# A change to a kernel

A Trainium2 kernel in Tile. Each change is traced through the code before it is run; then its result is given, and at the end why.

## The inputs

From the reference program:

~~~python
D_MODEL = 1024
BATCH = 1
SEQ = 512
DEPTH = 2
GRID_W = 64
CTX_LEN = 256
D_FF = 2752
N_MOD = 9
EPS = 1e-6
D_FOURIER = D_MODEL // 2
FOURIER_CH = 128
FOURIER_GROUPS = D_FOURIER // FOURIER_CH
D_SGU = D_MODEL // 2
SGU_CH = 128
SGU_GROUPS = D_SGU // SGU_CH
CHUNK = 128
HEAD_DIM = 128
N_HEADS = D_MODEL // HEAD_DIM
N_KV_HEADS = 2
GROUP = N_HEADS // N_KV_HEADS
ROPE_AXIS_DIM = HEAD_DIM // 2
ROPE_THETA = 10000.0
Q_BLOCK = 128
kernel_name = "hybrid_fnet_gmlp_gqa_dit_prefix"
_drawn_inputs = setup_inputs
def setup_inputs(seed: int = 0) -> dict:
    key = jax.random.key(seed)
    ks = jax.random.split(key, 24)
    n_even = (DEPTH + 1) // 2
    n_odd = DEPTH // 2
    def nrm(k, shape, fan_in, s=1.0):
        return s * jax.random.normal(k, shape, jnp.float32) * (fan_in ** -0.5)
    def gain(k, shape):
        return 1.0 + 0.05 * jax.random.normal(k, shape, jnp.float32)
    return {
        "x": jax.random.normal(ks[0], (BATCH, SEQ, D_MODEL), jnp.float32),
        "c": jax.random.normal(ks[1], (BATCH, D_MODEL), jnp.float32),
        "ctx": jax.random.normal(ks[2], (BATCH, CTX_LEN, D_MODEL), jnp.float32),
        "c_ctx": jax.random.normal(ks[3], (D_MODEL,), jnp.float32),
        "w_mod": nrm(ks[4], (DEPTH, D_MODEL, N_MOD * D_MODEL), D_MODEL, 0.5),
        "b_mod": 0.02 * jax.random.normal(ks[5], (DEPTH, N_MOD * D_MODEL), jnp.float32),
        "g_ffn1": gain(ks[6], (DEPTH, D_MODEL)),
        "w_ffn1_gu": nrm(ks[7], (DEPTH, D_MODEL, 2 * D_FF), D_MODEL),
        "w_ffn1_down": nrm(ks[8], (DEPTH, D_FF, D_MODEL), D_FF),
        "g_mix": gain(ks[9], (DEPTH, D_MODEL)),
        "g_ffn2": gain(ks[10], (DEPTH, D_MODEL)),
        "w_ffn2_gu": nrm(ks[11], (DEPTH, D_MODEL, 2 * D_FF), D_MODEL),
        "w_ffn2_down": nrm(ks[12], (DEPTH, D_FF, D_MODEL), D_FF),
        "g_final": gain(ks[13], (D_MODEL,)),
        "w_in_ab": nrm(ks[14], (n_even, D_MODEL, D_FOURIER + 2 * D_SGU), D_MODEL),
        "g_v": gain(ks[15], (n_even, SGU_GROUPS, SGU_CH)),
        "w_s": nrm(ks[16], (n_even, SGU_GROUPS, CHUNK, CHUNK), CHUNK, 0.5),
        "b_s": 1.0 + 0.02 * jax.random.normal(ks[17], (n_even, SGU_GROUPS, CHUNK), jnp.float32),
        "w_out_ab": nrm(ks[18], (n_even, D_FOURIER + D_SGU, D_MODEL), D_FOURIER + D_SGU),
        "w_qkv": nrm(ks[19], (n_odd, D_MODEL, (N_HEADS + 2 * N_KV_HEADS) * HEAD_DIM), D_MODEL),
        "g_q": gain(ks[20], (n_odd, HEAD_DIM)),
        "g_k": gain(ks[21], (n_odd, HEAD_DIM)),
        "w_o": nrm(ks[22], (n_odd, N_HEADS * HEAD_DIM, D_MODEL), N_HEADS * HEAD_DIM),
    }
def setup_inputs(seed=0):
    import zlib
    import numpy as np
    out = dict(_drawn_inputs(seed))
    spreads = {}
    factors = {'ctx': 5.036,
     'g_ffn1': 5.199,
     'g_mix': 4.412,
     'g_ffn2': 5.621,
     'g_v': 8.0,
     'b_s': 8.0,
     'g_q': 8.0,
     'g_k': 8.0}
    for name, (base, spread) in spreads.items():
        noise = np.random.default_rng([zlib.crc32(name.encode()), seed]).standard_normal(out[name].shape)
        drawn = base * np.exp(spread * noise) if base else spread * noise
        out[name] = __import__('jax').numpy.asarray(drawn.astype(out[name].dtype))
    for name, factor in factors.items():
        out[name] = (out[name] * factor).astype(out[name].dtype)
    return out
~~~

## The kernel

This version passes the check below. Parts that the changes do not touch are left out, as marked.

~~~python
from contextlib import ExitStack
import concourse.bass as bass
import concourse.tile as tile
from concourse import mybir
from concourse._compat import with_exitstack
F32 = mybir.dt.float32
F32R = mybir.dt.float32r
AF = mybir.ActivationFunctionType
ALU = mybir.AluOpType
AX = mybir.AxisListType
P = 128
D = 1024
NK = D // P
SEQ = 512
CTX = 256
TOK = SEQ + CTX
DEPTH = 2
D_FF = 2752
NF = 22
HALF = 64
N_MOD = 9
EPS = 1e-6
HEADS = 8
ATT_SCALE = P ** -0.5
# ... lines 25 to 37 stand in the diff
    work = ctx.enter_context(tc.tile_pool(name="work", bufs=2))
    psA = ctx.enter_context(tc.tile_pool(name="psA", bufs=2, space=PSUM))
    psB = ctx.enter_context(tc.tile_pool(name="psB", bufs=3, space=PSUM))
    psM = ctx.enter_context(tc.tile_pool(name="psM", bufs=1, space=PSUM))
    def slot(dt=F32, nm="S"):
        return acts.tile([P, TOK], dt, name=nm, tag="S")
    def load_const(nm):
        t = const.tile(list(a[nm].shape), F32, name=nm)
# ... lines 46 to 72 stand in the diff
        return (hi[:, :kn * n].rearrange("p (k n) -> p k n", n=n), lo[:, :kn * n].rearrange("p (k n) -> p k n", n=n))
    def mm3(out, st, mv, first, last):
# ... lines 75 to 94 stand in the diff
        acc = [work.tile([P, 512], F32, name="macc", tag=f"macc{v}", bufs=1) for v in vecs]
        for q in range(4):
            raw = mraw.tile([P, 2, 512], F32, name="mraw", tag="mraw")
            nc.sync.dma_start(out=raw, in_=a["wmod"][l, cb, q])
            for v, ac in zip(vecs, acc):
# ... lines 100 to 111 stand in the diff
            nc.vector.tensor_reduce(out=red[:, i * 16:i * 16 + 16], in_=tr.rearrange("p (b i) -> p b i", i=32), op=ALU.add, axis=AX.X)
        n = 16 * len(vecs)
        nc.tensor.matmul(out=ps[:, :n], lhsT=sel, rhs=red[:, :n], start=True, stop=True)
        for i, v in enumerate(vecs):
            pv = ps[:, i * 16:i * 16 + 16].rearrange("p (t j) -> p t j", j=4)
            for j in range(4):
                r = slice(32 * j, 32 * j + 32)
                nc.vector.tensor_tensor(out=mods[l][v][r, cb * 4:cb * 4 + 4], in0=pv[r, :, j], in1=bmod[r, l, cb * 4:cb * 4 + 4], op=ALU.add)
        yield
    class Background:
        def __init__(self):
            self.todo = []
        def add(self, l, cbs, vecs):
# ... lines 125 to 143 stand in the diff
        return t
    def rstd_newton(out, ms, r0, u):
        nc.scalar.activation(r0, ms, AF.Abs_reciprocal_sqrt, bias=eps)
        nc.vector.scalar_tensor_tensor(out=u, in0=r0, scalar=-0.5, in1=r0, op0=ALU.mult, op1=ALU.mult)
        nc.vector.scalar_tensor_tensor(out=u, in0=ms, scalar=EPS, in1=u, op0=ALU.add, op1=ALU.mult)
        nc.vector.scalar_tensor_tensor(out=out, in0=u, scalar=1.5, in1=r0, op0=ALU.add, op1=ALU.mult)
# ... lines 150 to 157 stand in the diff
                nc.scalar.activation(self.sum[:, :self.w], src, AF.Square)
            else:
                sq = work.tile([P, 512], F32, name="sq", tag="sq")
                nc.scalar.activation(sq[:, :self.w], src, AF.Square)
                nc.vector.tensor_tensor(out=self.sum[:, :self.w], in0=self.sum[:, :self.w], in1=sq[:, :self.w], op=ALU.add)
            self.n += 1
        def rstd(self):
            w = self.w
            ps = psM.tile([P, 512], F32, name="psM", tag="M")
            nc.tensor.matmul(out=ps[:, :w], lhsT=ones, rhs=self.sum[:, :w], start=True, stop=True)
            r = work.tile([P, 512], F32, name="rstd", tag="rstd", bufs=1)
# ... lines 169 to 210 stand in the diff
                            mm3(gp, (whi[:, k], wlo[:, k]), cut(h[k], c0, w), k == 0, k == NK - 1)
                        gsrc, usrc = gp[HALF:P], gp[0:HALF]
# ... lines 213 to 274 stand in the diff
        nc.sync.dma_start(out=t, in_=a[nm].partition_broadcast(P))
        return t
# ... lines 277 to 306 stand in the diff
            rstd_newton(rs, ss, r0, u0)
            for g in range(2):
                hd = pr * 2 + g
                for t in range(6):
                    vt = vg[g][:, t * P:(t + 1) * P]
                    nc.vector.scalar_tensor_tensor(out=vt, in0=vt, scalar=rs[:, t * 2 + g:t * 2 + g + 1], in1=gv[:, hd * P:(hd + 1) * P], op0=ALU.mult, op1=ALU.mult)
                vhi, vlo = slot(F32R, "vhi"), slot(F32R, "vlo")
                split(vhi, vlo, vg[g])
                pa = psA.tile([P, 1024], F32, name="psA", tag="A")
# ... lines 316 to 341 stand in the diff
                cnx[cs, half] = [table(f"cnx{cs}{half}_{part}", 2 * FSYM, "S") for part in ("hi", "lo")]
        for g in range(4):
            cshi = [slot(F32R, "cshi") for _ in range(2)]
            cslo = [slot(F32R, "cslo") for _ in range(2)]
            for tp in range(3):
                pb = psB.tile([P, 512], F32, name="psB", tag="B")
                for tt in range(2):
                    t = tp * 2 + tt
                    mm3(pb[:, tt * 256:tt * 256 + 256], cut(aT[g], t * P, P), (ccs[0][:, :256], ccs[1][:, :256]), True, True)
                pv = pb.rearrange("p (t s c) -> p t s c", t=2, s=2)
# ... lines 352 to 355 left out
            pa = psA.tile([P, 1024], F32, name="psA", tag="A")
            for s in range(2):
                for t in range(4):
                    tb = cnx[s, t // 2]
                    b0 = (t % 2) * FSYM
                    mm3(pa[:, s * 512:s * 512 + FSYM], (cshi[s][:, t * P:(t + 1) * P], cslo[s][:, t * P:(t + 1) * P]),
                        (tb[0][:, b0:b0 + FSYM], tb[1][:, b0:b0 + FSYM]), t == 0, t == 3)
            pb = psB.tile([P, 512], F32, name="psB", tag="B")
            for i in range(4):
                t, s = divmod(i, 2)
# ... lines 366 to 374 stand in the diff
            split(feats[g][0][:, 512:], feats[g][1][:, 512:], pb[:, :256])
# ... lines 376 to 384 stand in the diff
            for i, nm in enumerate(("cos", "sin")):
                nc.sync.dma_start(out=t[:, i], in_=a["r" + nm])
                rope[z + nm] = t[:, i]
        for z, g in (("q", gq), ("k", gk)):
            c_, s_ = rope[z + "cos"], rope[z + "sin"]
            nc.vector.tensor_tensor(out=c_, in0=c_, in1=g[:, None, :].to_broadcast([P, 4, P]), op=ALU.mult)
            sv = s_.rearrange("p t (x y i) -> p t x y i", x=2, y=2)
            gvw = g.rearrange("p (x y i) -> p x y i", x=2, y=2)
            for y in range(2):
                for x in range(2):
# ... lines 395 to 401 stand in the diff
            for y in range(2):
                nc.vector.tensor_tensor(out=tv[:, :, y], in0=sv[:, :, 1 - y], in1=sn[:, :, y], op=ALU.mult)
            nc.vector.tensor_tensor(out=dst, in0=src, in1=c_.rearrange("p t c -> p (t c)"), op=ALU.mult)
            nc.vector.tensor_tensor(out=dst, in0=dst, in1=tmp, op=ALU.add)
        wk = load_weight(a["wqkv"][0], NK, 256)
        kn = [slot(F32, "kn") for _ in range(2)]
        ss = work.tile([P, 12], F32, name="vss", tag="vss", bufs=1)
# ... lines 409 to 435 stand in the diff
            for t in range(4, 6):
                nc.vector.scalar_tensor_tensor(out=kr[:, t * P:(t + 1) * P], in0=kn[g][:, t * P:(t + 1) * P], scalar=rs[:, g * 6 + t:g * 6 + t + 1],
                                               in1=gk, op0=ALU.mult, op1=ALU.mult)
            pa = psA.tile([P, 1024], F32, name="psA", tag="A")
            for t in range(6):
                nc.tensor.transpose(pa[:, t * P:(t + 1) * P], kr[:, t * P:(t + 1) * P], ident)
            kt = (slot(F32R, "kThi"), slot(F32R, "kTlo"))
# ... lines 443 to 472 stand in the diff
        for hd in range(HEADS):
            kv = hd // 4
            qs = (slot(F32R, "qhi"), slot(F32R, "qlo"))
            split(qs[0][:, :512], qs[1][:, :512], qT[hd][:, :512])
            of = (slot(F32R, "ohi"), slot(F32R, "olo"))
            for half in range(2):
                pthi = wsplit.tile([P, 2048], F32R, name="pthi", tag="whi")
# ... lines 480 to 483 left out
                for tt in range(2):
                    t = half * 2 + tt
                    pa = psA.tile([P, 1024], F32, name="psA", tag="A")
                    for c0, w in (X, C):
                        mm3(pa[:, c0:c0 + w], cut(qs, t * P, P), cut(kT[kv], c0, w), True, True)
                    st = work.tile([P, 4], F32, name="st", tag="st", bufs=4)
# ... lines 490 to 492 left out
                    pt = slot(F32, "pt")
# ... lines 494 to 496 left out
                    pts.append(pt)
                for kp in range(3):
                    pb = psB.tile([P, 512], F32, name="psB", tag="B")
                    for kk in range(2):
                        for tt in range(2):
                            k = kp * 2 + kk
# ... lines 503 to 572 stand in the diff
    import numpy as np
    def parts(t):
        t = np.asarray(t, np.float64)
        bits = t.astype(np.float32).view(np.uint32).astype(np.uint64)
        bits = ((bits + 0x7FF + ((bits >> 12) & 1)) >> 12) << 12
        hi = bits.astype(np.uint32).view(np.float32)
# ... lines 579 to 596 left out
    row = (tok // 64).astype(np.float32)[:, None] * inv.astype(np.float32)
# ... lines 598 to 601 left out
    out["rcos"], out["rsin"] = lay(np.cos(ang)), lay(np.sin(ang) * sgn)
    out["ident"] = np.eye(P, dtype=np.float32)
    out["sel4"] = (k[:, None] % 32 == k[None] % 32).astype(np.float32)
    return out
def layout(i):
    import numpy as np
# ... lines 608 to 614 stand in the diff
    o["wmod"] = i["w_mod"].reshape(DEPTH, 4, 2, P, 18, 512).transpose(0, 4, 1, 3, 2, 5)
    gu = np.stack([i["w_ffn1_gu"], i["w_ffn2_gu"]], 1).reshape(DEPTH * 2, NK, P, 2, D_FF)
    full = (NF - 1) * P
    o["wgu"] = gu[..., :full].reshape(DEPTH * 2, NK, P, 2, NF - 1, P).transpose(0, 4, 2, 1, 3, 5).reshape(DEPTH * 2, NF - 1, P, NK, 256)
    o["wgut"] = gu[:, :, :, ::-1, full:].transpose(0, 2, 1, 3, 4).reshape(DEPTH * 2, P, NK, P)
    dn = np.stack([i["w_ffn1_down"], i["w_ffn2_down"]], 1).reshape(DEPTH * 2, D_FF, D)
    dn = np.concatenate([dn, np.zeros((DEPTH * 2, NF * P - D_FF, D), np.float32)], 1)
    o["wdn"] = dn.reshape(DEPTH * 2, NF, P, 4, 256).transpose(0, 3, 2, 1, 4)
    tiles = lambda w: w.reshape(NK, P, -1, 256).transpose(2, 1, 0, 3)
    o["win"] = tiles(i["w_in_ab"][0])[[4, 5, 2, 3, 0, 1]]
    o["wout"] = tiles(i["w_out_ab"][0])
    o["wqkv"] = tiles(i["w_qkv"][0])[[4, 5, 0, 1, 2, 3]]
    o["wo"] = tiles(i["w_o"][0])
# ... lines 628 to 634 left out
def kernel(**inputs):
# ... lines 636 to 640 left out
    aps = {n: nc.dram_tensor(n, v.shape, mybir.dt.from_np(v.dtype), kind="ExternalInput").ap() for n, v in arrays.items()}
    aps["outT"] = nc.dram_tensor("outT", (D, SEQ), F32, kind="ExternalOutput").ap()
# ... lines 643 to 646 left out
~~~

## The check

Each version is built for the chip and then run in the instruction-level simulator with its race detector on. The run must end, and the outputs must be finite and agree with the reference within bounds. A version can fail by a data race, a semaphore race, a deadlock, NaN or inf, wrong values, a read of memory that it has not written, or a refusal by the build. The simulator fills memory that was never written with NaN and refuses most reads of bytes that still belong to an earlier tile. Tile gives a tile its slot at its first write; tiles of one tag take their slots in the order in which the code first writes them, while other ready work may be reordered; a deadlock over slots is found when the kernel is built.

## Change 1, to the kernel above

~~~diff
--- before.py
+++ after.py
@@ -25,13 +25,17 @@
 FSYM = 258
 CHUNKS = [(0, 6), (6, 12), (12, 18), (18, 22)]
 X = (0, SEQ)
+LATER = 300
+WSTEP = 1024
+XA = (0, SEQ // 2)
+XB = (SEQ // 2, SEQ // 2)
 C = (SEQ, CTX)
 @with_exitstack
 def net(ctx: ExitStack, tc: tile.TileContext, a: dict, upto: int = 99):
     nc = tc.nc
     PSUM = bass.MemoryType.PSUM
     const = ctx.enter_context(tc.tile_pool(name="const", bufs=1))
-    acts = ctx.enter_context(tc.tile_pool(name="acts", bufs=32))
+    acts = ctx.enter_context(tc.tile_pool(name="acts", bufs=34))
     wraw = ctx.enter_context(tc.tile_pool(name="wraw", bufs=2))
     wsplit = ctx.enter_context(tc.tile_pool(name="wsplit", bufs=2))
     mraw = ctx.enter_context(tc.tile_pool(name="mraw", bufs=3))
@@ -46,27 +50,25 @@
         nc.sync.dma_start(out=t, in_=a[nm])
         return t
     sc = load_const("cvec")
+    ident = load_const("ident")
     xs = [const.tile([P, TOK], F32, name=f"x{d}") for d in range(NK)]
-    for d in range(NK):
-        nc.sync.dma_start(out=xs[d], in_=a["xT"][d])
-    bmod = load_const("bmod")
-    gn = load_const("gnorm")
-    sel = load_const("sel4")
     ones = const.tile([P, P], F32, name="ones")
     nc.vector.memset(ones, 1.0 / D)
     eps = const.tile([P, 1], F32, name="eps")
     nc.vector.memset(eps, EPS)
     nc.scalar.activation(sc, sc, AF.Silu)
     mods = [[const.tile([P, N_MOD * NK], F32, name=f"mod{l}{v}") for v in range(2)] for l in range(DEPTH)]
+    def f32(t):
+        return t.bitcast(F32)
     def split(hi, lo, src):
         nc.scalar.copy(hi, src)
-        nc.vector.tensor_tensor(out=lo, in0=src, in1=hi.bitcast(F32), op=ALU.subtract)
+        nc.vector.tensor_tensor(out=lo, in0=src, in1=f32(hi), op=ALU.subtract)
     def load_weight(src, kn, n):
         raw = wraw.tile([P, 2048], F32, name="raw", tag="raw")
         hi = wsplit.tile([P, 2048], F32R, name="whi", tag="whi")
         lo = wsplit.tile([P, 2048], F32R, name="wlo", tag="wlo")
         nc.sync.dma_start(out=raw[:, :kn * n].rearrange("p (k n) -> p k n", n=n), in_=src)
-        step = max(1, 1024 // n) * n
+        step = max(1, WSTEP // n) * n
         for s in range(0, kn * n, step):
             e = min(kn * n, s + step)
             split(hi[:, s:e], lo[:, s:e], raw[:, s:e])
@@ -75,20 +77,21 @@
         nc.tensor.matmul(out=out, lhsT=st[0], rhs=mv[0], start=first, stop=False)
         nc.tensor.matmul(out=out, lhsT=st[0], rhs=mv[1], start=False, stop=False)
         nc.tensor.matmul(out=out, lhsT=st[1], rhs=mv[0], start=False, stop=last)
-    def mod_block_pe(l, cb):
-        raws = []
-        for q in range(4):
-            raw = mraw.tile([P, 2, 512], F32, name="mraw", tag="mraw")
-            nc.sync.dma_start(out=raw, in_=a["wmod"][l, cb, q])
-            raws.append(raw)
-        ps = psM.tile([P, 512], F32, name="psM", tag="M")
-        for q in range(4):
-            for kk in range(2):
-                for t in range(4):
-                    k = q * 2 + kk
-                    nc.tensor.matmul(out=ps[:, 2 * t:2 * t + 2], lhsT=raws[q][:, kk, t * P:(t + 1) * P], rhs=sc[:, :, k],
-                                     start=(k == 0 and t == 0), stop=(k == 7), skip_group_check=True)
-        pv = ps[:, 0:8].rearrange("p (t v) -> p t v", v=2)
+    def mod_load(l, cb):
+        raws = [slot(F32, "mraw0") for _ in range(NK)]
+        for k in range(NK):
+            nc.sync.dma_start(out=raws[k][:, :512], in_=a["wmod"][l, cb, k // 2][:, k % 2])
+        return raws
+    def mod_block_pe(l, cb, raws):
+        ps = psB.tile([P, 512], F32, name="psB", tag="B")
+        for k in range(NK):
+            nc.tensor.matmul(out=ps[0:2], lhsT=sc[:, k], rhs=raws[k][:, :512], start=k == 0, stop=k == NK - 1)
+        row = work.tile([P, 512], F32, name="mrow", tag="sq")
+        nc.scalar.copy(row[0:2], ps[0:2])
+        pt = psM.tile([P, 512], F32, name="psM", tag="M")
+        for t in range(4):
+            nc.tensor.transpose(pt[:, 2 * t:2 * t + 2], row[0:2, t * P:(t + 1) * P], ident[0:2, 0:2])
+        pv = pt[:, 0:8].rearrange("p (t v) -> p t v", v=2)
         for v in range(2):
             nc.vector.tensor_tensor(out=mods[l][v][:, cb * 4:cb * 4 + 4], in0=pv[:, :, v], in1=bmod[:, l, cb * 4:cb * 4 + 4], op=ALU.add)
     def mod_block(l, cb, vecs):
@@ -100,12 +103,12 @@
                 for kk in range(2):
                     k = q * 2 + kk
                     if k == 0:
-                        nc.vector.tensor_scalar(out=ac, in0=raw[:, kk], scalar1=sc[:, v, k:k + 1], scalar2=None, op0=ALU.mult)
+                        nc.vector.tensor_scalar(out=ac, in0=raw[:, kk], scalar1=sc[:, k, v:v + 1], scalar2=None, op0=ALU.mult)
                     else:
-                        nc.vector.scalar_tensor_tensor(out=ac, in0=raw[:, kk], scalar=sc[:, v, k:k + 1], in1=ac, op0=ALU.mult, op1=ALU.add)
+                        nc.vector.scalar_tensor_tensor(out=ac, in0=raw[:, kk], scalar=sc[:, k, v:v + 1], in1=ac, op0=ALU.mult, op1=ALU.add)
             yield
         ps = psM.tile([P, 512], F32, name="psM", tag="M")
-        red = work.tile([P, 32], F32, name="mred", tag="mred")
+        red = work.tile([P, 32], F32, name="mred", tag="mred", bufs=1)
         for i, (v, ac) in enumerate(zip(vecs, acc)):
             tr = work.tile([P, 512], F32, name="mtr", tag="sq")
             nc.vector.transpose(tr, ac)
@@ -125,19 +128,24 @@
             for cb in cbs:
                 self.todo.append(mod_block(l, cb, vecs))
         def step(self, n=1):
-            while n and self.todo:
-                try:
-                    next(self.todo[0])
-                    n -= 1
-                except StopIteration:
-                    self.todo.pop(0)
+            with tc.high_priority(offset=-LATER):
+                while n and self.todo:
+                    try:
+                        next(self.todo[0])
+                        n -= 1
+                    except StopIteration:
+                        self.todo.pop(0)
         def drain(self):
             self.step(10 ** 6)
     bg = Background()
-    def norm_scale(l, v, gi, m):
-        t = const.tile([P, NK], F32, name=f"gs{l}{v}{gi}")
-        nc.vector.scalar_tensor_tensor(out=t, in0=mods[l][v][:, m * 8:m * 8 + 8], scalar=1.0, in1=gn[:, gi], op0=ALU.add, op1=ALU.mult)
-        return t
+    scales = {}
+    def norm_scale(l, v, gi, m, d0=0, d1=NK):
+        key = (l, v, gi)
+        if key not in scales:
+            scales[key] = const.tile([P, NK], F32, name=f"gs{l}{v}{gi}")
+        nc.vector.scalar_tensor_tensor(out=scales[key][:, d0:d1], in0=mods[l][v][:, m * 8 + d0:m * 8 + d1], scalar=1.0, in1=gn[:, gi, d0:d1],
+                                       op0=ALU.add, op1=ALU.mult)
+        return scales[key]
     def half_gate(l, v, m):
         t = const.tile([P, NK], F32, name=f"hg{l}{v}{m}")
         nc.vector.tensor_scalar(out=t, in0=mods[l][v][:, m * 8:m * 8 + 8], scalar1=0.5, scalar2=None, op0=ALU.mult)
@@ -150,8 +158,9 @@
     class Norm:
         def __init__(self, cols):
             self.c0, self.w = cols
-            self.sum = work.tile([P, self.w], F32, name="ssum", tag=f"ssum{self.c0}", bufs=1)
+            self.sum = work.tile([P, 512 if self.c0 == 0 else 256], F32, name="ssum", tag="ssumA" if self.c0 == 0 else "ssumB", bufs=1)
             self.n = 0
+            self.r = None
         def add(self, d):
             src = xs[d][:, self.c0:self.c0 + self.w]
             if self.n == 0:
@@ -169,42 +178,50 @@
             r0 = work.tile([P, 512], F32, name="sq", tag="sq")
             rstd_newton(r[:, :w], ps[:, :w], r0[:, :w], self.sum[:, :w])
             return r
-    def normalise(norm, h, gs, shift):
+    def normalise(norm, h, gs, shift, d0=0, d1=NK):
         c0, w = norm.c0, norm.w
-        r = norm.rstd()
-        for d in range(NK):
-            t = work.tile([P, 512], F32, name="ht", tag="ht")
-            nc.vector.tensor_tensor(out=t[:, :w], in0=xs[d][:, c0:c0 + w], in1=r[:, :w], op=ALU.mult)
-            nc.scalar.activation(t[:, :w], t[:, :w], AF.Identity, scale=gs[:, d:d + 1], bias=shift[:, d:d + 1])
-            split(h[d][0][:, c0:c0 + w], h[d][1][:, c0:c0 + w], t[:, :w])
+        if norm.r is None:
+            norm.r = norm.rstd()
+        for d in range(d0, d1):
+            hi, lo = cut(h[d], c0, w)
+            t = slot(F32, "t")[:, :w]
+            nc.vector.tensor_tensor(out=t, in0=xs[d][:, c0:c0 + w], in1=norm.r[:, :w], op=ALU.mult)
+            nc.scalar.activation(t, t, AF.Identity, scale=gs[:, d:d + 1], bias=shift[:, d:d + 1])
+            split(hi, lo, t)
     def new_h():
         return [(slot(F32R, "hhi"), slot(F32R, "hlo")) for _ in range(NK)]
     def cut(pair, c0, w):
         return (pair[0][:, c0:c0 + w], pair[1][:, c0:c0 + w])
-    def ffn(l, which, h, groups, hgs, norms, bg_steps):
+    def ffn(l, which, h, groups, hgs, bg_steps, first=None, last=None, norms=None, done=None, pre=None):
         i = l * 2 + which
+        first, last = first or groups, last or groups
         for f0, f1 in CHUNKS:
             gt = {}
             for f in range(f0, f1):
                 full = f < NF - 1
-                if full:
+                if f == 0 and pre:
+                    whi, wlo = pre
+                elif full:
                     whi, wlo = load_weight(a["wgu"][i, f], NK, 256)
                 else:
                     whi, wlo = load_weight(a["wgut"][i], NK, P)
-                tail = 0 if full else HALF
                 rows = P if full else HALF
-                gf = work.tile([P, TOK], F32, name="gf", tag="gf")
-                for c0, w in groups:
-                    if c0 == 0:
+                gf = slot(F32, "gf")
+                fgroups = first if f == 0 else groups
+                for c0, w in fgroups:
+                    if c0 < SEQ:
                         ps = psA.tile([P, 1024], F32, name="psA", tag="A")
                         gp, up = ps[:, 0:w], ps[:, 512:512 + w]
                     else:
                         ps = psB.tile([P, 512], F32, name="psB", tag="B")
                         gp, up = ps[:, 0:w], ps[:, 256:256 + w]
                     if full:
-                        for o, cs in ((gp, slice(0, P)), (up, slice(P, 256))):
-                            for k in range(NK):
-                                mm3(o, (whi[:, k, cs], wlo[:, k, cs]), cut(h[k], c0, w), k == 0, k == NK - 1)
+                        order = [(o, k) for o in range(2) for k in range(NK)]
+                        if f == 0 and c0 < SEQ:
+                            order = [(o, k) for k in range(NK) for o in range(2)]
+                        for o, k in order:
+                            cs = slice(o * P, o * P + P)
+                            mm3((gp, up)[o], (whi[:, k, cs], wlo[:, k, cs]), cut(h[k], c0, w), k == 0, k == NK - 1)
                         gsrc, usrc = gp, up
                     else:
                         for k in range(NK):
@@ -213,62 +230,94 @@
                     gv = gf[:rows, c0:c0 + w]
                     nc.scalar.activation(gv, gsrc, AF.Silu)
                     nc.vector.tensor_tensor(out=gv, in0=usrc, in1=gv, op=ALU.mult)
+                wd = groups[-1][0] + groups[-1][1]
                 ghi, glo = slot(F32R, "ghi"), slot(F32R, "glo")
-                wd = groups[-1][0] + groups[-1][1]
                 split(ghi[:rows, :wd], glo[:rows, :wd], gf[:rows, :wd])
                 gt[f] = (ghi[:rows], glo[:rows])
                 bg.step(bg_steps)
-            lastc = f1 == NF
-            for dp in range(4):
-                whi, wlo = load_weight(a["wdn"][i, dp, :, f0:f1], f1 - f0, 256)
-                pa = psA.tile([P, 1024], F32, name="psA", tag="A")
-                for gi, (c0, w) in enumerate(groups):
-                    for dd in range(2):
-                        d = dp * 2 + dd
-                        cs = slice(dd * P, dd * P + P)
-                        if c0 == 0:
-                            o = pa[:, dd * 512:dd * 512 + w]
-                        else:
-                            if dd == 0:
-                                pb = psB.tile([P, 512], F32, name="psB", tag="B")
-                            o = pb[:, dd * 256:dd * 256 + w]
-                        for f in range(f0, f1):
-                            r = P if f < NF - 1 else HALF
-                            mm3(o, (whi[:r, f - f0, cs], wlo[:r, f - f0, cs]), cut(gt[f], c0, w), f == f0, f == f1 - 1)
-                        xv = xs[d][:, c0:c0 + w]
-                        nc.vector.scalar_tensor_tensor(out=xv, in0=o, scalar=hgs[gi][:, d:d + 1], in1=xv, op0=ALU.mult, op1=ALU.add)
-                        if lastc:
-                            norms[gi].add(d)
-    def out_proj(wname, feats, groups, gates, norms):
-        for dp in range(4):
-            whi, wlo = load_weight(a[wname][dp], NK, 256)
-            pa = psA.tile([P, 1024], F32, name="psA", tag="A")
-            for gi, (c0, w) in enumerate(groups):
-                for dd in range(2):
-                    d = dp * 2 + dd
-                    cs = slice(dd * P, dd * P + P)
-                    if c0 == 0:
-                        o = pa[:, dd * 512:dd * 512 + w]
-                    else:
-                        if dd == 0:
-                            pb = psB.tile([P, 512], F32, name="psB", tag="B")
-                        o = pb[:, dd * 256:dd * 256 + w]
-                    for k in range(NK):
-                        mm3(o, (whi[:, k, cs], wlo[:, k, cs]), cut(feats[k], c0, w), k == 0, k == NK - 1)
-                    xv = xs[d][:, c0:c0 + w]
-                    nc.vector.scalar_tensor_tensor(out=xv, in0=o, scalar=gates[gi][:, d:d + 1], in1=xv, op0=ALU.mult, op1=ALU.add)
-                    norms[gi].add(d)
-    def proj_T(w, h, cs, evac):
-        for c0, wd in (X, C):
+            def down(w, d, c0, wd, o):
+                for f in range(f0, f1):
+                    r = P if f < NF - 1 else HALF
+                    mm3(o, (w[0][:r, f - f0], w[1][:r, f - f0]), cut(gt[f], c0, wd), f == f0, f == f1 - 1)
+                xv = xs[d][:, c0:c0 + wd]
+                nc.vector.scalar_tensor_tensor(out=xv, in0=o, scalar=hgs[c0 >= SEQ][:, d:d + 1], in1=xv, op0=ALU.mult, op1=ALU.add)
+            if f1 < NF:
+                for dp in range(4):
+                    w = load_weight(a["wdn"][i, dp, :, f0:f1], f1 - f0, 256)
+                    project(dp, w, groups, down)
+            else:
+                ws = []
+                for dq in range(2):
+                    ws.append(load_weight2([a["wdn"][i, dq * 2 + z, :, f0:f1] for z in range(2)], f1 - f0))
+                for gi, (c0, wd) in enumerate(last):
+                    for dp in range(4):
+                        w = [z[:, dp % 2] for z in ws[dp // 2]]
+                        project(dp, w, [(c0, wd)], down, norms[gi].add)
+                    done[gi]()
+    def project(dp, w, groups, body, after=None):
+        for c0, wd in groups:
+            if c0 < SEQ:
+                ps, pitch = psA.tile([P, 1024], F32, name="psA", tag="A"), 512
+            else:
+                ps, pitch = psB.tile([P, 512], F32, name="psB", tag="B"), 256
+            for dd in range(2):
+                cs = slice(dd * P, dd * P + P)
+                body([z[:, :, cs] for z in w], dp * 2 + dd, c0, wd, ps[:, dd * pitch:dd * pitch + wd])
+                if after:
+                    after(dp * 2 + dd)
+    def load_weight2(srcs, kn):
+        raw = wraw.tile([P, 2048], F32, name="raw", tag="raw")
+        hi = wsplit.tile([P, 2048], F32R, name="whi", tag="whi")
+        lo = wsplit.tile([P, 2048], F32R, name="wlo", tag="wlo")
+        n = kn * 256
+        for z, src in enumerate(srcs):
+            zs = slice(z * n, z * n + n)
+            nc.sync.dma_start(out=raw[:, zs].rearrange("p (k n) -> p k n", n=256), in_=src)
+            split(hi[:, zs], lo[:, zs], raw[:, zs])
+        return [t[:, :2 * n].rearrange("p (z k n) -> p z k n", z=2, n=256) for t in (hi, lo)]
+    def out_proj(wname, feats, groups, gates, norms, done):
+        def body(w, d, c0, wd, o):
+            for k in range(NK):
+                mm3(o, (w[0][:, k], w[1][:, k]), cut(feats[k], c0, wd), k == 0, k == NK - 1)
+            xv = xs[d][:, c0:c0 + wd]
+            nc.vector.scalar_tensor_tensor(out=xv, in0=o, scalar=gates[c0 >= SEQ][:, d:d + 1], in1=xv, op0=ALU.mult, op1=ALU.add)
+        ws = {}
+        for dp, gi in ((0, 0), (0, 1), (1, 0), (1, 1), (2, 0), (3, 0), (2, 1), (3, 1)):
+            if gi == 0:
+                ws[dp] = load_weight(a[wname][dp], NK, 256)
+            project(dp, ws[dp], [groups[gi]], body, norms[gi].add)
+            if dp == 3:
+                done[gi]()
+    def proj_T(w, h, evac):
+        pa = psA.tile([P, 1024], F32, name="psA", tag="A")
+        for k in range(NK):
+            for g in range(2):
+                cs = slice(g * P, g * P + P)
+                mm3(pa[:, g * 512:g * 512 + SEQ], (w[0][:, k, cs], w[1][:, k, cs]), cut(h[k], *X), k == 0, k == NK - 1)
+        for g in range(2):
+            evac(pa[:, g * 512:g * 512 + SEQ], g, *X)
+        pb = psB.tile([P, 512], F32, name="psB", tag="B")
+        for g in range(2):
+            cs = slice(g * P, g * P + P)
+            for k in range(NK):
+                mm3(pb[:, g * 256:g * 256 + CTX], (w[0][:, k, cs], w[1][:, k, cs]), cut(h[k], *C), k == 0, k == NK - 1)
+            evac(pb[:, g * 256:g * 256 + CTX], g, *C)
+    def proj_nat(w, h, tiles, evac, first=False):
+        if first:
+            pas = [psA.tile([P, 1024], F32, name="psA", tag="A") for _ in range(2)]
+            for k in range(NK):
+                for t in range(4):
+                    o = pas[t // 2][:, (t % 2) * 512:(t % 2) * 512 + 256]
+                    mm3(o, cut(h[k], t * P, P), (w[0][:, k], w[1][:, k]), k == 0, k == NK - 1)
+            for t in range(4):
+                evac(pas[t // 2][:, (t % 2) * 512:(t % 2) * 512 + 256], t)
+        for t in tiles:
+            if first and t < 4:
+                continue
             pb = psB.tile([P, 512], F32, name="psB", tag="B")
             for k in range(NK):
-                mm3(pb[:, :wd], (w[0][:, k, cs], w[1][:, k, cs]), cut(h[k], c0, wd), k == 0, k == NK - 1)
-            evac(pb[:, :wd], c0, wd)
-    def proj_nat(w, h, t, evac):
-        pb = psB.tile([P, 512], F32, name="psB", tag="B")
-        for k in range(NK):
-            mm3(pb[:, :256], cut(h[k], t * P, P), (w[0][:, k], w[1][:, k]), k == 0, k == NK - 1)
-        evac(pb[:, :256])
+                mm3(pb[:, :256], cut(h[k], t * P, P), (w[0][:, k], w[1][:, k]), k == 0, k == NK - 1)
+            evac(pb[:, :256], t)
     def keep(dt=F32):
         return mraw.tile([P, 1024], dt, name="keep", tag="mraw")
     def row_const(t, nm):
@@ -277,30 +326,28 @@
     def mixer0(h):
         rows = keep()
         gv, bs = row_const(rows[:, :512], "gv"), row_const(rows[:, 512:], "bs")
-        wst = work.tile([P, 512], F32, name="wst", tag="ht")
+        ws = keep(F32R)
+        wst = slot(F32, "wst")[:, :512]
         nc.sync.dma_start(out=wst.rearrange("p (h q) -> p h q", q=P), in_=a["wsT"])
-        ws = keep(F32R)
         split(ws[:, :512], ws[:, 512:], wst)
         wshi, wslo = (ws[:, i * 512:i * 512 + 512].rearrange("p (h q) -> p h q", q=P) for i in range(2))
         feats = [None] * NK
         for pr in range(2):
+            wu = load_weight(a["win"][2 + pr], NK, 256)
+            uT = [slot(F32, "uT") for _ in range(2)]
+            def evac_u(ps, g, c0, wd):
+                nc.scalar.activation(uT[g][:, c0:c0 + wd], ps, AF.Gelu_apprx_tanh)
+            proj_T(wu, h, evac_u)
             wv = load_weight(a["win"][pr], NK, 256)
             vg = [slot(F32, "vg") for _ in range(2)]
             ss = work.tile([P, 12], F32, name="vss", tag="vss", bufs=1)
-            for t in range(6):
-                def evac(ps):
-                    for g in range(2):
-                        vt = vg[g][:, t * P:(t + 1) * P]
-                        nc.scalar.activation(vt, ps[:, g * P:(g + 1) * P], AF.Gelu_apprx_tanh)
-                        junk = work.tile([P, 512], F32, name="sq", tag="sq")
-                        nc.scalar.activation(junk[:, :P], vt, AF.Square, scale=P ** -0.5, accum_out=ss[:, t * 2 + g:t * 2 + g + 1])
-                proj_nat(wv, h, t, evac)
-            wu = load_weight(a["win"][2 + pr], NK, 256)
-            uT = [slot(F32, "uT") for _ in range(2)]
-            for g in range(2):
-                def evac(ps, c0, wd):
-                    nc.scalar.activation(uT[g][:, c0:c0 + wd], ps, AF.Gelu_apprx_tanh)
-                proj_T(wu, h, slice(g * P, g * P + P), evac)
+            def evac_v(ps, t):
+                for g in range(2):
+                    vt = vg[g][:, t * P:(t + 1) * P]
+                    nc.scalar.activation(vt, ps[:, g * P:(g + 1) * P], AF.Gelu_apprx_tanh)
+                    junk = work.tile([P, 512], F32, name="sq", tag="sq")
+                    nc.scalar.activation(junk[:, :P], vt, AF.Square, scale=P ** -0.5, accum_out=ss[:, t * 2 + g:t * 2 + g + 1])
+            proj_nat(wv, h, range(6), evac_v)
             rs = work.tile([P, 12], F32, name="vrs", tag="vrs", bufs=1)
             r0 = work.tile([P, 12], F32, name="vr0", tag="vr0", bufs=1)
             u0 = work.tile([P, 12], F32, name="vu0", tag="vu0", bufs=1)
@@ -316,26 +363,25 @@
                 for t in range(6):
                     ts = slice(t * P, (t + 1) * P)
                     mm3(pa[:, ts], (vhi[:, ts], vlo[:, ts]), (wshi[:, hd], wslo[:, hd]), True, True)
-                mx = work.tile([P, TOK], F32, name="gf", tag="gf")
+                mx = slot(F32, "mx")
                 nc.vector.tensor_tensor(out=mx.rearrange("p (t q) -> p t q", q=P), in0=pa[:, :TOK].rearrange("p (t q) -> p t q", q=P),
                                         in1=bs[:, None, hd * P:(hd + 1) * P].to_broadcast([P, 6, P]), op=ALU.add)
                 nc.vector.tensor_tensor(out=mx, in0=mx, in1=uT[g], op=ALU.mult)
                 feats[4 + hd] = (slot(F32R, "fhi"), slot(F32R, "flo"))
-                split(feats[4 + hd][0], feats[4 + hd][1], mx)
+                split(*feats[4 + hd], mx)
         aT = [(slot(F32R, "ahi"), slot(F32R, "alo")) for _ in range(4)]
         for pr in range(2):
             wa = load_weight(a["win"][4 + pr], NK, 256)
-            for g in range(2):
-                def evac(ps, c0, wd):
-                    hi, lo = cut(aT[pr * 2 + g], c0, wd)
-                    split(hi, lo, ps)
-                proj_T(wa, h, slice(g * P, g * P + P), evac)
+            def evac_a(ps, g, c0, wd):
+                hi, lo = cut(aT[pr * 2 + g], c0, wd)
+                split(hi, lo, ps)
+            proj_T(wa, h, evac_a)
         def table(nm, n, tag):
-            t = wraw.tile([P, 2048], F32R, name=nm, tag="raw") if tag == "raw" else acts.tile([P, TOK], F32R, name=nm, tag="S")
+            t = acts.tile([P, TOK], F32R, name=nm, tag="S") if tag == "S" else wsplit.tile([P, 2048], F32R, name=nm, tag=tag)
             nc.gpsimd.dma_start(out=t[:, :n], in_=a[nm])
             return t
         ccs = [table("ccs_hi", 256, "S"), table("ccs_lo", 256, "S")]
-        ctx_t = [table("cnc_hi", 1024, "raw"), table("cnc_lo", 1024, "raw")]
+        ctx_t = [table("cnc_hi", 1024, "whi"), table("cnc_lo", 1024, "wlo")]
         cnx = {}
         for cs in range(2):
             for half in range(2):
@@ -366,9 +412,9 @@
                 tt = slice((4 + t) * P, (5 + t) * P)
                 b0 = i * 256
                 mm3(pb[:, :256], (cshi[s][:, tt], cslo[s][:, tt]), (ctx_t[0][:, b0:b0 + 256], ctx_t[1][:, b0:b0 + 256]), i == 0, i == 3)
-            q = work.tile([P, 512], F32, name="fq", tag="ht")
+            q = work.tile([P, 512], F32, name="fq", tag="sq")
             nc.scalar.copy(q[:, 0:257], pa[:, 512:512 + 257])
-            ft = work.tile([P, TOK], F32, name="gf", tag="gf")
+            ft = slot(F32, "ft")
             nc.vector.tensor_tensor(out=ft[:, 0:257], in0=pa[:, 0:257], in1=q[:, 0:257], op=ALU.subtract)
             nc.vector.tensor_tensor(out=ft[:, 511:256:-1], in0=pa[:, 1:256], in1=q[:, 1:256], op=ALU.add)
             split(feats[g][0][:, :512], feats[g][1][:, :512], ft[:, :512])
@@ -376,9 +422,7 @@
         return feats
     def attention(h):
         misc = keep()
-        ident = misc[:, :P]
-        nc.sync.dma_start(out=ident, in_=a["ident"])
-        gq, gk = row_const(misc[:, P:2 * P], "gq"), row_const(misc[:, 2 * P:3 * P], "gk")
+        gq, gk = row_const(misc[:, :P], "gq"), row_const(misc[:, P:2 * P], "gk")
         rope = {}
         for z in "qk":
             t = keep().rearrange("p (s t c) -> p s t c", s=2, c=P)
@@ -395,7 +439,7 @@
                     nc.vector.tensor_tensor(out=sv[:, :, x, y], in0=sv[:, :, x, y], in1=gvw[:, None, x, 1 - y].to_broadcast([P, 4, 32]), op=ALU.mult)
         def rope_apply(dst, src, z):
             c_, s_ = rope[z + "cos"], rope[z + "sin"]
-            tmp = work.tile([P, 512], F32, name="rt", tag="macc0", bufs=1)
+            tmp = work.tile([P, 512], F32, name="rt", tag="sq")
             sv = src.rearrange("p (b y i) -> p b y i", y=2, i=32)
             tv = tmp.rearrange("p (b y i) -> p b y i", y=2, i=32)
             sn = s_.rearrange("p t (x y i) -> p (t x) y i", y=2, i=32)
@@ -409,27 +453,25 @@
         def sumsq(out, src):
             junk = work.tile([P, 512], F32, name="sq", tag="sq")
             nc.scalar.activation(junk[:, :P], src, AF.Square, scale=P ** -0.5, accum_out=out)
-        for t in range(6):
-            def evac(ps):
-                for g in range(2):
-                    kt = kn[g][:, t * P:(t + 1) * P]
-                    nc.scalar.copy(kt, ps[:, g * P:(g + 1) * P])
-                    sumsq(ss[:, g * 6 + t:g * 6 + t + 1], kt)
-            proj_nat(wk, h, t, evac)
+        def evac_k(ps, t):
+            for g in range(2):
+                kt = kn[g][:, t * P:(t + 1) * P]
+                nc.scalar.copy(kt, ps[:, g * P:(g + 1) * P])
+                sumsq(ss[:, g * 6 + t:g * 6 + t + 1], kt)
+        proj_nat(wk, h, range(6), evac_k, first=True)
         rs = work.tile([P, 12], F32, name="vrs", tag="vrs", bufs=1)
         r0 = work.tile([P, 12], F32, name="vr0", tag="vr0", bufs=1)
         u0 = work.tile([P, 12], F32, name="vu0", tag="vu0", bufs=1)
         rstd_newton(rs, ss, r0, u0)
         wv = load_weight(a["wqkv"][1], NK, 256)
         vn = [(slot(F32R, "vhi"), slot(F32R, "vlo")) for _ in range(2)]
-        for t in range(6):
-            def evac(ps):
-                for g in range(2):
-                    split(vn[g][0][:, t * P:(t + 1) * P], vn[g][1][:, t * P:(t + 1) * P], ps[:, g * P:(g + 1) * P])
-            proj_nat(wv, h, t, evac)
+        def evac_v(ps, t):
+            for g in range(2):
+                split(vn[g][0][:, t * P:(t + 1) * P], vn[g][1][:, t * P:(t + 1) * P], ps[:, g * P:(g + 1) * P])
+        proj_nat(wv, h, range(6), evac_v)
         kT = []
         for g in range(2):
-            kr = work.tile([P, TOK], F32, name="gf", tag="gf")
+            kr = kn[g]
             rope_apply(kr[:, :512], kn[g][:, :512], "k")
             for t in range(4):
                 nc.scalar.activation(kr[:, t * P:(t + 1) * P], kr[:, t * P:(t + 1) * P], AF.Copy, scale=rs[:, g * 6 + t:g * 6 + t + 1])
@@ -443,30 +485,29 @@
             split(kt[0], kt[1], pa[:, :TOK])
             kT.append(kt)
         qT = []
-        qss = const.tile([P, 32], F32, name="qss")
-        qscale = const.tile([P, 32], F32, name="qscale")
+        qss = misc[:, 256:288]
+        qscale = misc[:, 288:320]
         for qp in range(4):
             wq = load_weight(a["wqkv"][2 + qp], NK, 256)
-            qn = [work.tile([P, 512], F32, name="qn", tag="ht") for _ in range(2)]
-            for t in range(4):
-                def evac(ps):
-                    for g in range(2):
-                        qt = qn[g][:, t * P:(t + 1) * P]
-                        nc.scalar.copy(qt, ps[:, g * P:(g + 1) * P])
-                        hd = qp * 2 + g
-                        sumsq(qss[:, hd * 4 + t:hd * 4 + t + 1], qt)
-                proj_nat(wq, h, t, evac)
+            qn = [slot(F32, "qn") for _ in range(2)]
+            def evac_q(ps, t):
+                for g in range(2):
+                    qt = qn[g][:, t * P:(t + 1) * P]
+                    nc.scalar.copy(qt, ps[:, g * P:(g + 1) * P])
+                    hd = qp * 2 + g
+                    sumsq(qss[:, hd * 4 + t:hd * 4 + t + 1], qt)
+            proj_nat(wq, h, range(4), evac_q)
             for g in range(2):
-                qr = work.tile([P, TOK], F32, name="gf", tag="gf")
-                rope_apply(qr[:, :512], qn[g], "q")
+                qr = qn[g]
+                rope_apply(qr[:, :512], qn[g][:, :512], "q")
                 pb = psB.tile([P, 512], F32, name="psB", tag="B")
                 for t in range(4):
                     nc.tensor.transpose(pb[:, t * P:(t + 1) * P], qr[:, t * P:(t + 1) * P], ident)
                 qt = slot(F32, "qT")
                 nc.scalar.copy(qt[:, :512], pb)
                 qT.append(qt)
-        u1 = work.tile([P, 32], F32, name="qu1", tag="qu1", bufs=1)
-        u2 = work.tile([P, 32], F32, name="qu2", tag="qu2", bufs=1)
+        u1 = misc[:, 320:352]
+        u2 = misc[:, 352:384]
         rstd_newton(qscale, qss, u1, u2)
         nc.vector.tensor_scalar(out=qscale, in0=qscale, scalar1=ATT_SCALE, scalar2=None, op0=ALU.mult)
         feats = []
@@ -503,70 +544,86 @@
                             nc.tensor.transpose(pb[:, kk * 256 + tt * P:kk * 256 + (tt + 1) * P], pts[tt][:, k * P:(k + 1) * P], ident)
                     pv = pb.rearrange("p (k q) -> p k q", q=256)
                     split(ph[:, kp * 2:kp * 2 + 2], pl[:, kp * 2:kp * 2 + 2], pv)
-                po = psB.tile([P, 512], F32, name="psB", tag="B")
+                po = psM.tile([P, 512], F32, name="psM", tag="M")
                 for k in range(6):
                     mm3(po[:, :256], cut(vn[kv], k * P, P), (ph[:, k], pl[:, k]), k == 0, k == 5)
                 split(of[0][:, half * 256:half * 256 + 256], of[1][:, half * 256:half * 256 + 256], po[:, :256])
             feats.append(of)
         return feats
-    both = [X, C]
-    nx, ncx = Norm(X), Norm(C)
-    for d in range(NK):
-        nx.add(d)
-    for d in range(NK):
-        ncx.add(d)
-    for cb in (0, 2, 1, 3):
-        mod_block_pe(0, cb)
     def sh(l, v, m):
         return mods[l][v][:, m * 8:m * 8 + 8]
-    def prep(l, gi, m, nx, ncx, ctxlive=True):
-        h = new_h()
-        normalise(nx, h, norm_scale(l, 0, gi, m + 1), sh(l, 0, m))
-        if ctxlive:
-            normalise(ncx, h, norm_scale(l, 1, gi, m + 1), sh(l, 1, m))
-        return h
+    class Stage:
+        def __init__(self, l, gi, m, groups):
+            self.l, self.gi, self.m = l, gi, m
+            self.norms = [Norm(g) for g in groups]
+            self.h = None
+            self.done = [lambda n=n: self.make(n) for n in self.norms]
+        def make(self, n, d0=0, d1=NK):
+            if self.h is None:
+                self.h = new_h()
+            v = int(n.c0 >= SEQ)
+            normalise(n, self.h, norm_scale(self.l, v, self.gi, self.m + 1, d0, d1), sh(self.l, v, self.m), d0, d1)
+    both = [X, C]
+    bmod = load_const("bmod")
+    gn = load_const("gnorm")
+    raws = {cb: mod_load(0, cb) for cb in (0, 2)}
+    st = Stage(0, 0, 0, both)
+    for d in range(NK):
+        nc.sync.dma_start(out=xs[d], in_=a["xT"][d])
+        for n in st.norms:
+            n.add(d)
+    pre = load_weight(a["wgu"][0, 0], NK, 256)
+    raws.update({cb: mod_load(0, cb) for cb in (1, 3)})
+    sel = load_const("sel4")
+    for cb in (0, 2):
+        mod_block_pe(0, cb, raws[cb])
+    st.make(st.norms[0], 0, 4)
+    for cb in (1, 3):
+        mod_block_pe(0, cb, raws[cb])
+    st.make(st.norms[0], 4, 8)
+    st.make(st.norms[1])
     bg.add(0, range(4, 18), (0, 1))
-    h = prep(0, 0, 0, nx, ncx)
-    bg.step(10)
     hg = [half_gate(0, v, 2) for v in range(2)]
-    nx, ncx = Norm(X), Norm(C)
-    ffn(0, 0, h, both, hg, [nx, ncx], 3)
+    nxt = Stage(0, 2, 3, both)
+    ffn(0, 0, st.h, both, hg, 4, pre=pre, norms=nxt.norms, done=nxt.done)
     bg.drain()
     if upto >= 1:
-        h = prep(0, 2, 3, nx, ncx)
-        feats = mixer0(h)
-        nx, ncx = Norm(X), Norm(C)
-        out_proj("wout", feats, both, [sh(0, 0, 5), sh(0, 1, 5)], [nx, ncx])
+        st = nxt
+        feats = mixer0(st.h)
+        nxt = Stage(0, 4, 6, both)
+        out_proj("wout", feats, both, [sh(0, 0, 5), sh(0, 1, 5)], nxt.norms, nxt.done)
     if upto >= 2:
+        st = nxt
         bg.add(1, range(0, 10), (0, 1))
         bg.add(1, range(10, 18), (0,))
-        h = prep(0, 4, 6, nx, ncx)
         hg = [half_gate(0, v, 8) for v in range(2)]
-        nx, ncx = Norm(X), Norm(C)
-        ffn(0, 1, h, both, hg, [nx, ncx], 4)
+        nxt = Stage(1, 1, 0, both)
+        ffn(0, 1, st.h, both, hg, 5, norms=nxt.norms, done=nxt.done)
         bg.drain()
     if upto >= 3:
-        h = prep(1, 1, 0, nx, ncx)
+        st = nxt
         hg = [half_gate(1, v, 2) for v in range(2)]
-        nx, ncx = Norm(X), Norm(C)
-        ffn(1, 0, h, both, hg, [nx, ncx], 0)
+        nxt = Stage(1, 3, 3, both)
+        ffn(1, 0, st.h, both, hg, 0, norms=nxt.norms, done=nxt.done)
     if upto >= 4:
-        h = prep(1, 3, 3, nx, ncx)
-        feats = attention(h)
-        nx = Norm(X)
-        out_proj("wo", feats, [X], [sh(1, 0, 5)], [nx])
+        st = nxt
+        feats = attention(st.h)
+        nxt = Stage(1, 5, 6, [XA, XB])
+        out_proj("wo", feats, [XA, XB], [sh(1, 0, 5)], nxt.norms, nxt.done)
     if upto >= 5:
-        h = prep(1, 5, 6, nx, None, False)
+        st = nxt
         hg = [half_gate(1, 0, 8)]
-        nx = Norm(X)
-        ffn(1, 1, h, [X], hg, [nx], 0)
-    if upto >= 6:
-        r = nx.rstd()
-        for d in range(NK):
-            t = work.tile([P, 512], F32, name="ht", tag="ht")
-            nc.vector.scalar_tensor_tensor(out=t, in0=xs[d][:, :512], scalar=gn[:, 6, d:d + 1], in1=r, op0=ALU.mult, op1=ALU.mult)
-            nc.sync.dma_start(out=a["outT"][d * P:(d + 1) * P], in_=t)
-    else:
+        fin = [Norm(XA), Norm(XB)]
+        def final(n):
+            c0, w = n.c0, n.w
+            r = n.rstd()
+            for d in range(NK):
+                t = work.tile([P, 512], F32, name="ot", tag="sq")
+                nc.vector.scalar_tensor_tensor(out=t[:, :w], in0=xs[d][:, c0:c0 + w], scalar=gn[:, 6, d:d + 1], in1=r[:, :w], op0=ALU.mult, op1=ALU.mult)
+                nc.sync.dma_start(out=a["outT"][d * P:(d + 1) * P, c0:c0 + w], in_=t[:, :w])
+        done = [lambda n=n: final(n) for n in fin] if upto >= 6 else [lambda: None] * 2
+        ffn(1, 1, st.h, [X], hg, 0, first=[XA, XB], last=[XA, XB], norms=fin, done=done)
+    if upto < 6:
         for d in range(NK):
             nc.sync.dma_start(out=a["outT"][d * P:(d + 1) * P], in_=xs[d][:, :512])
 def tables():
@@ -608,7 +665,7 @@
     i = {n: np.asarray(v) for n, v in i.items()}
     o = {}
     cols = lambda v: v.reshape(-1, NK, P).transpose(2, 0, 1)
-    o["cvec"] = cols(np.stack([i["c"][0], i["c_ctx"]]))
+    o["cvec"] = cols(np.stack([i["c"][0], i["c_ctx"]])).transpose(0, 2, 1)
     o["xT"] = np.concatenate([i["x"][0].T, i["ctx"][0].T], 1).reshape(NK, P, TOK)
     o["bmod"] = i["b_mod"].reshape(DEPTH, N_MOD * NK, P).transpose(2, 0, 1)
     o["gnorm"] = cols(np.concatenate([i["g_ffn1"], i["g_mix"], i["g_ffn2"], i["g_final"][None]]))
~~~

### Trace

1. The hunks in order.
- Constants: `LATER`, `WSTEP`, `XA`, `XB` are added, and `acts` goes from 32 to 34 slots.
- Loads: `ident` becomes a const tile; the `xs`, `bmod`, `gn` and `sel` loads move to the end of the function.
- Modulation: `mod_load` puts blocks into tag "S"; `mod_block_pe` uses psB, tag "sq", psM and transposes; `sc` is indexed `[:, k, v]`.
- Background: `step` runs under a lower priority; `norm_scale` is cached and can be partial.
- Norm: the ssum tags are renamed, `norm.r` is cached, `normalise` takes t from "S".
- ffn, `project`, `load_weight2`, `out_proj`, `proj_T`, `proj_nat` are regrouped by column group with `done` callbacks.
- mixer0 and attention: scratch moves from "gf"/"ht" to "S" or "sq"; `ctx_t` moves to whi/wlo; qss, qscale, u1, u2 move into `misc`; `po` goes to psM.
- Driver: `Stage` replaces `prep`; the `bg.step(10)` before the first half gates disappears; a split final norm is added.
- Layout: `cvec` is transposed to (P, NK, 2).

2. Space. "S" grows by 2 × 3072 = 6144 bytes. The work pool loses "ht" (4096), "gf" (6144) and one 128-byte mred. Const gains ident (512) and loses qss and qscale (256); work also loses qu1 and qu2 (256). The net is a fall of about 4.2 KiB, so space closes. PSUM stays at 2 × 2 + 3 + 1 = 8 banks.

3. `mod_block_pe` operands. `lhsT=sc[:, k]` is [128, 2] and the moving operand is [128, 512], so `ps[0:2]` fills one bank. A single group runs from k = 0 to k = 7. The copy writes `row[0:2]`; four transposes read exactly those two rows against `ident[0:2, 0:2]` and write columns 0 to 7 of `pt`. The PSUM page says packed transposes in one bank are harmless because nothing accumulates. `ident` and `sc` are both loaded before use, and `cvec` has the matching transposed layout. Legal.

4. Do the startup slots deadlock? `raws` for cb 0 and 2 take 16 slots, and those for cb 1 and 3 take 16 more, making 32. The first t and `hhi` take slots 33 and 34; the first `hlo` needs a slot that a finished raw frees, for example one of the raws of cb 0. Those end at `mod_block_pe(0, 0, ...)`, which needs only `bmod`, psB, sq and psM. So the wait is satisfied.

5. Which mods columns exist after the startup blocks? A block cb writes `mods[l][v][:, cb * 4:cb * 4 + 4]`.
- cb 0: columns 0–3; cb 2: columns 8–11.
- cb 1: columns 4–7; cb 3: columns 12–15.

`st.make(st.norms[0], 0, 4)` reads scale columns 8–11 and shift columns 0–3, which cb 0 and 2 wrote. The second half reads 12–15 and 4–7, written by cb 1 and 3. So the normalisation has its inputs. Columns 16 to 71 are not written yet.

6. The next lines are `bg.add(0, range(4, 18), (0, 1))` and `hg = [half_gate(0, v, 2) for v in range(2)]`. Is anything emitted between them? `add` only does `self.todo.append(mod_block(l, cb, vecs))`; `mod_block` contains `yield`, so it is a generator and the call runs none of its body. No `step` lies between. `half_gate` emits `in0=mods[l][v][:, m * 8:m * 8 + 8]` with m = 2, which is columns 16–23. Their writers are blocks cb 4 and cb 5.

7. Where do those blocks get emitted? The first `bg.step(bg_steps)` is inside `ffn`, after f = 0, with 4 steps. One block takes four yields in the q loop and one at its end, so 5 steps. Block cb 4 writes during the second call, after f = 1, and cb 5 during the third, after f = 2. In the earlier version the removed `bg.step(10)` ran exactly 2 × 5 steps, that is cb 4 and 5, before the half gates. That line has gone and nothing replaces it.

8. Can scheduling hide this? Tile tracks dependencies in traced order: the `half_gate` read comes first, so the later writes of columns 16–23 are ordered after it as write-after-read. `LATER` only lowers priority. The mods tiles have their slots already, by the writes of columns 0–15, and no other line writes columns 16–23 earlier. On every schedule the VectorE instruction therefore reads never-written bytes, filled with NaN. The half-gate tile is not recomputed: `down` multiplies by `hgs[c0 >= SEQ][:, d:d + 1]`, so if the read went through, all of `xs` would become NaN from the first chunk on.

9. Would the build refuse first? Slots in ffn: h 16, gt at most 12, gf 1 or 2, so at most 30 of 34. In the last chunk the old h is finished after f = 21; gt 8 plus new h 16 plus t is about 25. In mixer0 the peak is h 16 + feats 8 + aT 8 = 32, plus the two ccs tables 34; cnx then waits for h, which its last projection frees. In the Fourier loop: aT and feats hold 16 together, plus ccs 2, cnx 8, cs 4 and ft 1, giving 31. `out_proj` holds feats 16, new h 16 and t, giving 33. In attention at qp = 3: h 16, vn and kT 8, qT 6, qn 2, then two more qT make 34, which fits.

10. wsplit: `load_weight2` fills 2 × 4 × 256 = 2048 columns, and two pairs are live in two slots. `out_proj` keeps two weights at a time, in the order (2,0), (3,0), (2,1), (3,1). `ctx_t` occupies one slot of each tag until the Fourier loop ends, and its readers do not need a further weight. No cycle shows.

11. Remaining places.
- Background counts: 14 × 5 = 70 steps against 22 × 4 = 88, and 18 × 5 = 90 against 110, so the later `norm_scale` reads come after their blocks.
- The later `half_gate` calls follow a `bg.drain()`.
- In-place rope: tmp is formed from src before dst is overwritten, so the values hold.
- `proj_nat(first=True)` interleaves four groups in four separate banks, so no group clears another's bits.
- qss in `misc[:, 256:288]` does not overlap gq and gk, and all 32 columns are written before `rstd_newton`.

12. Weighing. The one certain fault is the read of mods columns 16–23 by the first half gates, before cb 4 and 5 are traced. No space, slot or operand refusal was found ahead of it. It can be reported as an unwritten read; the cause, and the first event, is the read. The forecast is a failure at that read, with NaN on the way as the near alternative.

Verdict before the run: it reads memory that it has not written, or goes out of bounds (chance of passing: 3 in 100).

### Result

The version read memory that it had not written, or went out of bounds.

~~~text
RuntimeError: Attempt to read data for sbuf tensor mod00_99 (id: 18) accessed memory that's uninitialized
~~~

## Trying a fix

Steps 6 to 8 found this fault. The message's `mod00_99` is `mods[0][0]`, whose columns 16–23 the first `half_gate` reads unwritten. A repair must trace blocks cb 4 and 5 before that call; restoring `bg.step(10)` there covers both values of v and leaves the regrouping intact.

~~~diff
--- before.py
+++ after.py
@@ -584,4 +584,5 @@
     st.make(st.norms[1])
     bg.add(0, range(4, 18), (0, 1))
+    bg.step(10)
     hg = [half_gate(0, v, 2) for v in range(2)]
     nxt = Stage(0, 2, 3, both)
~~~

Ten steps carry both blocks through their final writes, so columns 16–23 precede both half gates. The remaining 60 steps fit into 88 within `ffn`. No tile is added; `sel` is loaded, and the three mraw slots and the macc, sq and psM slots recycle in order. The lower priority delays but does not reorder dependent reads. The main risk is a later slot cycle or value fault that the early stop hid; the slot counts of steps 9 and 10 make it small. Chance of passing: 87 in 100.

The patched version passed the check.

The run confirms that tracing ten steps before the half gates is enough, and that no later slot cycle or value fault was hidden; it was not run on a chip. The patch cures the fault. It gives up starting `ffn` with no background block traced ahead. The half gates could instead be traced inside `ffn`, after f = 2 and before the first `down`. The regrouping hunks passed together, none tested alone.

## Why change 1 failed

The deciding rule, that unwritten bytes may as a rule not be read, comes from the check; that a write traced later cannot feed an earlier read comes from Tile's tracking of traced order. A chip (not run) would be harmed: the gate would hold half of whatever the bytes contained and scale the residual updates in `xs`.

The trace in hindsight. Steps 5 to 8 decided it, and they hold.
Step 2: "a fall of about 4.2 KiB". Its own terms give 10880 bytes removed against 6656 added, 4224 bytes, which is 4.125 KiB.
Step 4: "needs only `bmod`, psB, sq and psM". `mod_block_pe` also needs `sc`, `ident` and its raws; all are loaded earlier, so the closing stands.
Step 9's 31 for the Fourier loop rests on left-out lines, where `feats[g]` for g below 4 likely gets its tiles.
The failing run shows that the build got through; the passing run of the patched version, which leaves the slots and weights of steps 9 and 10 as they were, settles the doubts over them.

To carry over. When a change removes a step that ran queued generator work, list which columns that step wrote and check that every later read in trace order still follows their writers.
